# A change to a kernel

A Trainium2 kernel in raw Bass. Each change is traced through the code before it is run; then its result is given, and at the end why.

## The inputs

From the reference program:

~~~python
D_MODEL = 1024
BATCH = 1
SEQ = 1024
DEPTH = 1
EPS = 1e-6
RWKV_HEADS = 8
RWKV_HEAD_DIM = 64
D_RWKV = RWKV_HEADS * RWKV_HEAD_DIM
DECAY_LORA = 64
AAA_LORA = 64
GATE_LORA = 128
LN_X_EPS = 64e-5
MLA_HEADS = 8
QK_NOPE_DIM = 64
QK_ROPE_DIM = 32
QK_HEAD_DIM = QK_NOPE_DIM + QK_ROPE_DIM
V_HEAD_DIM = 64
D_MLA = MLA_HEADS * V_HEAD_DIM
Q_LORA = 256
KV_LORA = 128
ROPE_THETA = 10000.0
Q_BLOCK = 128
RWKV_COLS = 3 * D_RWKV + DECAY_LORA + AAA_LORA + GATE_LORA
MLA_COLS = Q_LORA + KV_LORA + QK_ROPE_DIM
N_BRANCHES = 2
D_IN = RWKV_COLS + MLA_COLS + N_BRANCHES * D_MODEL
D_BRANCH = 512
N_GROUPS = 4
EXPERTS_PER_GROUP = 8
N_EXPERTS = N_GROUPS * EXPERTS_PER_GROUP
TOP_K = 2
D_EXPERT = 256
kernel_name = "hybrid_rwkv7_mla_hmoe_adaln_block"
~~~

The reference program's inputs, by name, type and shape:

~~~text
x: float32 [1, 1024, 1024]
c: float32 [1, 1024]
positions: int32 [1, 1024]
w_ada: float32 [1, 1024, 6144]
b_ada: float32 [1, 6144]
g_norm_mix: float32 [1, 1024]
w_in: float32 [1, 1024, 4256]
mu_shift: float32 [1, 1792]
w0: float32 [1, 512]
w_decay_up: float32 [1, 64, 512]
a0: float32 [1, 512]
w_a_up: float32 [1, 64, 512]
w_g_up: float32 [1, 128, 512]
k_k: float32 [1, 512]
k_a: float32 [1, 512]
r_k: float32 [1, 8, 64]
ln_x_w: float32 [1, 512]
ln_x_b: float32 [1, 512]
g_q_a: float32 [1, 256]
w_uq: float32 [1, 256, 768]
g_kv_a: float32 [1, 128]
w_ukv: float32 [1, 128, 1024]
q_norm: float32 [1, 96]
k_norm: float32 [1, 96]
w_branch: float32 [1, 2, 512, 1024]
w_out: float32 [1, 1024, 1024]
g_norm_ffn: float32 [1, 1024]
w_router_group: float32 [1, 1024, 4]
b_router_group: float32 [1, 4]
w_router_expert: float32 [1, 1024, 32]
b_router_expert: float32 [1, 32]
w_e_gate: float32 [1, 32, 1024, 256]
w_e_up: float32 [1, 32, 1024, 256]
w_e_down: float32 [1, 32, 256, 1024]
~~~

## The kernel

This version passes the check below. Parts that the changes do not touch are left out, as marked.

~~~python
import math
from contextlib import ExitStack, contextmanager
import numpy as np
import concourse.bass as bass
from concourse import mybir
P = 128
D = 1024
SEQ = 1024
KD = D // P
NT = SEQ // P
EPS = 1e-6
HEADS = 8
N = 64
D_RWKV = HEADS * N
CT = D_RWKV // P
# ... lines 16 to 22 left out
NE, NG, EPG, FE = 32, 4, 8, 256
B = 3
NW = 3
NBLK = 48
SURE = 2 * SEQ // P
CHUNK = 64
LEVELS = [2, 4, 8, 16, 32]
DECAY = -math.exp(-0.5)
f32r = mybir.dt.float32r
f32 = mybir.dt.float32
i32 = mybir.dt.int32
u32 = mybir.dt.uint32
ALU = mybir.AluOpType
ACT = mybir.ActivationFunctionType
# ... lines 37 to 43 stand in the diff
    _at += _w
NCONST = _at
# ... lines 46 to 60 stand in the diff
    put("ones", 1.0)
    put("keep", np.broadcast_to(t % CHUNK != 0, (P, P)))
    put("freq", (10000.0 ** (-(np.arange(0, ROPE, 2) / ROPE)))[None, :])
    put("iota", np.arange(NBLK + 1)[None, :])
    put("id64", s % N == t[:, :N])
    put("thr", (np.arange(8) * P)[None, :])
    return c
PCOL = {}
_at = 0
for _name, _w in (("mu", RT), ("w0", CT), ("a0", CT), ("k_k", CT), ("k_a", CT), ("r_k", CT), ("ln_w", CT), ("ln_b", CT)):
    PCOL[_name] = (_at, _at + _w)
    _at += _w
NPCOL = _at
def lay_out(inputs):
    a = {n: np.asarray(v) for n, v in inputs.items()}
    o = dict(a)
    cols = [a[n].reshape(-1, P).T for n in
            ("mu_shift", "w0", "a0", "k_k", "k_a", "r_k", "ln_x_w", "ln_x_b")]
    o["pcol"] = np.concatenate(cols, 1)
# ... lines 80 to 86 left out
    o["w_router"] = np.concatenate([a["w_router_group"][0], a["w_router_expert"][0]], 1)\
        .reshape(KD, P, NG + NE).transpose(1, 0, 2)
    o["b_router"] = np.concatenate([a["b_router_group"], a["b_router_expert"]], 1)
    o["qk_gain"] = np.concatenate([a["q_norm"], a["k_norm"]], 1)
# ... lines 91 to 112 left out
def build(nc, x, c, w_ada, b_ada, g_norm_mix, g_norm_ffn, w_decay_up, w_a_up, w_g_up, g_q_a, w_uq, g_kv_a,
# ... lines 114 to 124 left out
    with ctx:
        def sb(st, name, shape, dt=f32):
            return st.enter_context(nc.sbuf_tensor(name, shape, dt))
# ... lines 128 to 152 left out
        ps = ctx.enter_context(nc.psum_tensor("ps", [P, 8, 512], f32))
        cst = sb(ctx, "cst", [P, NCONST])
# ... lines 155 to 159 left out
        YTM = sb(ctx, "YTM", [P, CT, SEQ])
# ... lines 161 to 170 left out
        def C(name):
            a, b = CONST[name]
            return cst[:, a:b]
# ... lines 174 to 179 left out
        class Rows:
# ... lines 181 to 195 left out
            def replicate(self, eng):
                eng.tensor_copy(self.crep[:], csig[:].unsqueeze(2).broadcast_to([P, KD, P])).then_inc(self.rep_s, 1)
# ... lines 198 to 217 left out
        with phase() as st:
# ... lines 219 to 226 left out
            with nc.Block() as block:
                @block.sync
                def _(sp):
# ... lines 230 to 232 left out
                    for dst, src in ((brow, b_ada[:, 0:2 * D]), (gmix, g_norm_mix)):
                        sp.dma_start(dst[:], src.broadcast_to(list(dst.shape))).then_inc(b_in, 16)
# ... lines 235 to 271 left out
        with phase() as st:
            hh = sb(st, "hh", [P, KD, SEQ], f32r)
# ... lines 274 to 292 left out
            with nc.Block() as block:
# ... lines 294 to 321 left out
                def _(act):
# ... lines 323 to 337 left out
                    for t in range(NT):
# ... lines 339 to 341 left out
                        for g in range(2):
                            act.wait_ge(tr, 2 * t + g + 1)
                            ks = slice(4 * g, 4 * g + 4)
# ... lines 345 to 423 left out
                def _(pe):
# ... lines 425 to 435 left out
                    for t in range(NT):
# ... lines 437 to 439 left out
                        for g in range(2):
# ... lines 441 to 444 left out
                            m.then_inc(tr, 1)
# ... lines 446 to 449 left out
                    def column_tile(b):
                        for n in range(2):
                            at = slice(n * 512, (n + 1) * 512)
# ... lines 453 to 473 left out
        with phase() as st:
# ... lines 475 to 482 left out
            with nc.Block() as block:
# ... lines 484 to 536 left out
                def _(pe):
                    pe.wait_ge(up_in, 32)
                    pe.wait_ge(low, 2)
                    for c_ in range(CT):
                        for j, (w, src, done) in enumerate(((wup[0:64], Z(WA)[0:64], dec),
# ... lines 542 to 544 left out
                            for n in range(2):
                                m = nc.tensor.matmul(ps[:, 2 * j + n], w[:, c_ * P:(c_ + 1) * P],
                                                     src[:, n * 512:(n + 1) * 512], start=True, stop=True)
                            m.then_inc(up_mm, 1)
                    for c_ in range(CT):
# ... lines 550 to 554 left out
                        for n in range(2):
                            m = nc.tensor.matmul(ps[:, 6 + n], C("heads"), sq[:, c_ % 2, n * 512:(n + 1) * 512],
                                                 start=True, stop=True)
                        m.then_inc(ss_mm, 1)
                    pe.wait_ge(dec, CT)
                    pe.wait_ge(a_done, CT)
                    rows2.products(pe, 0, CH * KD)
        yrow = YTM[:].rearrange("p c (t n) -> p (c t) n", n=D_RWKV)
        with phase() as st:
            cum = sb(st, "cum", [P, CT, P])
            ex = sb(st, "ex", [P, 4, CT, P])
            nr = sb(st, "nr", [P, CT, 2, P])
            bd = sb(st, "bd", [P, CT, P])
            kd = sb(st, "kd", [P, CT, P])
# ... lines 569 to 583 stand in the diff
            def tok_rows(i, h):
# ... lines 585 to 593 stand in the diff
            NL = len(LEVELS)
# ... lines 595 to 603 stand in the diff
                    def prepare(z, zseq):
                        nc.gpsimd.tensor_copy(vst[:], z(V0)[:, :, zseq]).then_inc(sm["vst"], 1)
                        nc.gpsimd.tensor_tensor(rk[:], z(R0)[:, :, zseq], z(K0)[:, :, zseq], ALU.mult)\
                          .then_inc(sm["pmul"], 1)
                    def ahead(i):
                        n = SEQ + 1
# ... lines 610 to 616 stand in the diff
                        zseq = bass.ds(j * P + 1, P)
                        pool.wait_ge(over, j + 1)
                        wait("ex", 1)
                        nc.gpsimd.tensor_tensor(ce[:, 0], aa[:, :, seq], ex[:, 3], ALU.mult).then_inc(sm["pmul"], 1)
                        nc.gpsimd.tensor_tensor(ce[:, 1], zT[:, K0:K0 + CT, zseq], ex[:, 3], ALU.mult)\
                          .then_inc(sm["pmul"], 1)
                        wait("ex", 2)
                        for ch in range(2):
                            end = ex[:, 0, :, (ch + 1) * CHUNK - 1:(ch + 1) * CHUNK]
                            nc.gpsimd.tensor_tensor(dg[:, ch], C("id64").unsqueeze(1).broadcast_to([P, CT, N]),
# ... lines 627 to 647 stand in the diff
                        prepare(ahead, zseq)
                @block.scalar
                def _(act):
                    def exponentials():
                        nc.scalar.activation(ex[:, 2:4], ex[:, 2:4], ACT.Exp).then_inc(sm["ex"], 1)
                        nc.scalar.activation(ex[:, 0], cum[:], ACT.Exp).then_inc(sm["ex"], 1)
# ... lines 654 to 660 stand in the diff
                        nc.scalar.activation(tok[:].rearrange("p a c n -> p (a c n)"),
                                             ps[:, 1:4].rearrange("p a n -> p (a n)"), ACT.Copy).then_inc(sm["tok"], 1)
# ... lines 663 to 680 stand in the diff
                                exponentials()
                        for c_ in range(2):
# ... lines 683 to 693 stand in the diff
                    lw_next = lw_pad[:, P:].rearrange("p (c n) -> p c n", c=CT)
                    def scans(lw_, seq):
                        for c_ in range(CT):
                            nc.vector.tensor_tensor_scan(cum[:, c_], C("keep"),
                                                         lw_[:, c_, seq], 0.0, ALU.mult, ALU.add)\
                              .then_inc(sm["cum"], 1)
                    def exponents(before):
                        nc.vector.tensor_tensor(ex[:, 2], cum[:], before, ALU.subtract).then_inc(sm["pre"], 1)
                        end = chunks(cum[:])[:, :, CHUNK - 1:CHUNK]
                        nc.vector.tensor_tensor(chunks(ex[:, 3]), end.broadcast_to([P, 2 * CT, CHUNK]),
                                                chunks(cum[:]), ALU.subtract).then_inc(sm["pre"], 1)
# ... lines 705 to 711 stand in the diff
                        zseq = bass.ds(j * P + 1, P)
                        wait("ex", 1)
                        nc.vector.scalar_tensor_tensor(nr[:, :, 0], kk[:, :, seq], -1.0, ex[:, 2], ALU.mult, ALU.mult)\
                          .then_inc(sm["mul"], 1)
                        wait("ex", 2)
                        nc.vector.tensor_tensor(nr[:, :, 1], zT[:, R0:R0 + CT, zseq], ex[:, 0], ALU.mult)\
                          .then_inc(sm["mul"], 1)
                        wait("ex", 3)
# ... lines 720 to 734 stand in the diff
                        scans(lw_next, seq)
                        wait("cum", PER["cum"] + CT)
                        exponents(lw_next[:, :, seq])
# ... lines 738 to 773 stand in the diff
                            for c_ in range(CT):
                                m = nc.tensor.transpose(ps[:, bank, c_ * P:(c_ + 1) * P], src[:, c_], C("ident"))
                            m.then_inc(sm["tr"], 1)
                        wait("vst", 1)
                        four_transposes(3, vst)
                        wait("pmul", 1)
                        for c_ in range(CT):
                            m = nc.tensor.matmul(ps[:, 4, c_ * P:(c_ + 1) * P], headrk[:, c_], rk[:, c_],
                                                 start=True, stop=True)
                        m.then_inc(sm["bon"], 1)
                        wait("mul", 1)
                        four_transposes(0, nr[:, :, 0])
                        wait("pmul", 3)
# ... lines 787 to 815 stand in the diff
                                    wait("t0_ev", g + 1)
                                else:
# ... lines 818 to 881 stand in the diff
                        wait("st_ev", 2)
                        pe.sem_inc(over, 1)
        kst.close()
        with phase() as st:
            wg = sb(st, "wg", [P, D_RWKV])
            yc = sb(st, "yc", [P, NT, D_RWKV])
            sq = sb(st, "sq4", [P, 2, D_RWKV])
            mean = sb(st, "mean", [P, NT * HEADS])
            var = sb(st, "var", [P, NT * HEADS])
            part = sb(st, "part", [P, 2, CT, P])
            yT = sb(st, "yT", [P, CT, SEQ])
            gffn = sb(st, "gffn", [1, D])
            rows4 = Rows(st, 4 * D, 4)
            wg_in, cent, sq_s, var_s, root, yn, tr, gm, aff, fin, y_out, dch = sems(
                st, "wg_in", "cent", "sq_s", "var_s", "root4", "yn", "tr4", "gm4", "aff", "fin4", "y_out4", "dch4")
            def by_head(ap):
                return ap.rearrange("p (h n) -> p h n", n=N)
            with nc.Block() as block:
# ... lines 900 to 909 left out
                def _(dve):
                    link = Chain(dve, dch)
                    for t in range(NT):
                        hs = slice(t * HEADS, (t + 1) * HEADS)
# ... lines 914 to 926 left out
                    nc.vector.tensor_scalar(var[:], var[:], 1.0 / N, LN_EPS, ALU.mult, ALU.add).then_inc(var_s, 1)
                    dve.wait_ge(root, 1)
                    link(nc.vector.reciprocal(var[:], var[:]))
                    for t in range(NT + 2):
                        if t < NT:
                            hs = slice(t * HEADS, (t + 1) * HEADS)
# ... lines 933 to 954 left out
                def _(act):
# ... lines 956 to 962 left out
                    for t in range(NT):
                        act.wait_ge(tr, t + 1)
# ... lines 965 to 970 left out
                def _(pe):
# ... lines 972 to 974 left out
                    for t in range(NT):
# ... lines 976 to 982 left out
                        m.then_inc(tr, 1)
# ... lines 984 to 990 left out
        with ExitStack() as st5:
            qkT = sb(st5, "qkT", [P, QK, SEQ])
            vv = sb(st5, "vv", [P, NT, HEADS, N])
            with phase() as st:
# ... lines 995 to 1019 left out
                with nc.Block() as block:
                    @block.sync
                    def _(sp):
                        sp.dma_start(zm[:].rearrange("p t n -> p (t n)"), zm_dram).then_inc(m_in, 16)
                        sp.dma_start(posi[:], pos).then_inc(m_in, 16)
                        sp.dma_start(g_row[:].rearrange("p a n -> p (a n)"),
                                     qk_gain.broadcast_to([P, 2 * QKD])).then_inc(m_in, 16)
                        sp.dma_start(g_lat[:, 0:Q_LORA], g_q_a.broadcast_to([P, Q_LORA])).then_inc(m_in, 16)
                        sp.dma_start(g_lat[:, Q_LORA:], g_kv_a.broadcast_to([P, KV_LORA])).then_inc(m_in, 16)
# ... lines 1029 to 1032 left out
                        for a_ in range(free.shape[0]):
                            sp.dma_start(free[a_], zrow[:].unsqueeze(1).broadcast_to([P, 8, D])).then_inc(z_out, 16)
                        sp.wait_ge(z_out, 16 * free.shape[0])
                    @block.gpsimd
                    def _(pool):
# ... lines 1038 to 1044 left out
                        def rope_keys(t):
                            if t >= QB:
                                pool.wait_ge(trq, 4 * (t - QB + 1))
                            nc.gpsimd.tensor_copy(
                                qk[:, t % QB, HEADS:, N:QKD],
                                zm[:, t, Q_LORA + KV_LORA:].unsqueeze(1).broadcast_to([P, HEADS, ROPE])).then_inc(pe_ev, 1)
# ... lines 1051 to 1113 left out
                    def _(dve):
# ... lines 1115 to 1122 left out
                        for i, shift in enumerate((0.0, 0.25)):
# ... lines 1124 to 1127 left out
                            src = ang[:]
                            for part_ in two_pi_parts():
                                link(nc.vector.scalar_tensor_tensor(trig[:, i], turns[:], -part_, src,
                                                                    ALU.mult, ALU.add))
                                src = trig[:, i]
# ... lines 1133 to 1241 left out
            with phase() as st:
# ... lines 1243 to 1254 left out
                with nc.Block() as block:
                    @block.tensor
                    def _(pe):
                        def scores(n):
# ... lines 1259 to 1261 left out
                            bank = 2 * (n % 2)
# ... lines 1263 to 1267 left out
                            at = (i % 4) * P
                            o = ps[:, bank + i // 4, at:at + P]
                            nc.tensor.matmul(o, q, kT_[:, i * P:(i + 1) * P], start=True, stop=False)
                            nc.tensor.matmul(o, C("ident"), C("causal"), start=False, stop=True).then_inc(s_mm, 1)
# ... lines 1272 to 1310 left out
                    def _(act):
                        for n, (h, i) in enumerate(items):
# ... lines 1313 to 1315 left out
                            bank = 2 * (n % 2)
# ... lines 1317 to 1326 left out
                    def _(dve):
                        def peak(n):
                            h, i = items[n]
                            dve.wait_ge(s_mm, n + 1)
                            bank = 2 * (n % 2)
# ... lines 1332 to 1364 left out
        with phase() as st:
            M = alias("M", [P, 2, KD, SEQ])
            G = sb(st, "G", [P, 2, KD, SEQ])
            hs = alias("hs", [P, 2, KD, SEQ])
# ... lines 1369 to 1373 left out
            hh, hl = hs[:, 0], hs[:, 1]
# ... lines 1375 to 1378 left out
            PIECE = 2
# ... lines 1380 to 1392 left out
            with nc.Block() as block:
                @block.sync
                def _(sp):
                    def gate_weights(i, br):
                        src = w_gates[bass.ds(i + br * KD, 1)].rearrange("a p k n -> (a p) (k n)")
                        sp.dma_start(wraw[:, br], src).then_inc(w_in[br], 16)
                    def branch_weights(i, b):
                        src = w_br[bass.ds(i, 1)].rearrange("a p b k n -> (a p) (b k n)")
                        sp.dma_start(wraw[:, b], src).then_inc(w_in[b], 16)
                    gate_weights(0, 0)
                    for j in range(KD // PIECE):
                        rows = slice(PIECE * j, PIECE * (j + 1))
# ... lines 1405 to 1424 left out
                def _(pe):
                    def gate_tile(i, br, first):
# ... lines 1427 to 1429 left out
                        for k in range(KD):
# ... lines 1431 to 1433 left out
                            for n in range(2):
                                at = slice(n * 512, (n + 1) * 512)
# ... lines 1436 to 1443 left out
                    def branch_tile(i, b, first):
                        pe.wait_ge(w_lo, 2 * i + (b + 1 + N_GATES))
                        for br, mov in enumerate(((yh, yl), (vh, v_lo7))):
# ... lines 1447 to 1452 left out
                            for n in range(2):
                                at = slice(n * 512, (n + 1) * 512)
# ... lines 1455 to 1465 left out
                    for t in range(NT):
                        if t >= 4:
                            pe.wait_ge(o_ev, t - 3)
                        rows = slice(t * P, (t + 1) * P)
                        for k in range(KD):
# ... lines 1471 to 1473 left out
                            for n in range(2):
                                at = slice(n * 512, (n + 1) * 512)
# ... lines 1476 to 1479 left out
                def _(act):
# ... lines 1481 to 1484 left out
                    for j in range(KD // PIECE):
                        rows = slice(PIECE * j, PIECE * (j + 1))
# ... lines 1487 to 1505 left out
                    def merged(i):
                        act.wait_ge(m_add, i + 1)
                        src, dst = (g[:, bass.ds(i, 1)].rearrange("p a n -> p (a n)") for g in (G[:, 0], mh))
# ... lines 1509 to 1524 left out
                def _(dve):
# ... lines 1526 to 1529 left out
                    for j in range(KD // PIECE):
                        rows = slice(PIECE * j, PIECE * (j + 1))
# ... lines 1532 to 1584 left out
        with phase() as st:
# ... lines 1586 to 1601 left out
            both = sb(st, "both", [P, NT, NE])
# ... lines 1603 to 1614 left out
            with nc.Block() as block:
# ... lines 1616 to 1664 left out
                def _(dve):
# ... lines 1666 to 1688 left out
                    G, E = lg[:, :, 0:NG], lg[:, :, NG:]
# ... lines 1690 to 1774 left out
                    nc.tensor.matmul(ps[:, 6, 0:NT * NE], C("before"), sel, start=True, stop=True)
# ... lines 1776 to 1842 left out
                                last = nc.tensor.transpose(ps[:, g, j * P:(j + 1) * P], rows[:, 4 * g + j], C("ident"))
# ... lines 1844 to 1850 left out
                            last = nc.tensor.transpose(ps[:, 4, k * P:(k + 1) * P], hrows[:, k], C("ident"))
# ... lines 1852 to 1963 left out
            rows = sb(st, "rows", [P, 2 * NT, D])
# ... lines 1965 to 2009 left out
~~~

## The check

Each version is built for the chip and then run in the instruction-level simulator with its race detector on. The run must end, and the outputs must be finite and agree with the reference within bounds. A version can fail by a data race, a semaphore race, a deadlock, NaN or inf, wrong values, a read of memory that it has not written, or a refusal by the build. The simulator fills memory that was never written with NaN and refuses most reads of bytes that still belong to an earlier tile.

## Change 1, to the kernel above

~~~diff
--- before.py
+++ after.py
@@ -37,7 +37,7 @@
 AX = mybir.AxisListType
 CONST = {}
 _at = 0
-for _name, _w in (("ident", P), ("mask4", 4 * P), ("up1", P), ("offt", len(LEVELS) * P), ("causal", P),
+for _name, _w in (("ident", P), ("mask4", 4 * CHUNK), ("up1", CHUNK), ("offt", len(LEVELS) * CHUNK), ("causal", P),
                   ("heads", P), ("before", P), ("ones", P), ("keep", P), ("freq", 16), ("iota", NBLK + 1),
                   ("thr", 8), ("id64", N)):
     CONST[_name] = (_at, _at + _w)
@@ -46,15 +46,14 @@
 def const_table():
     c = np.zeros((P, NCONST), np.float32)
     s, t = np.arange(P)[:, None], np.arange(P)[None, :]
-    same = s // CHUNK == t // CHUNK
     def put(name, v):
         a, b = CONST[name]
         c[:, a:b] = v
     put("ident", s == t)
-    before, upto = (s < t) & same, (s <= t) & same
-    put("mask4", np.concatenate([before, upto, before, upto], 1))
-    put("up1", (s // 2 == t // 2) & (s < t))
-    put("offt", np.concatenate([(s // (2 * b) == t // (2 * b)) & (s // b < t // b) for b in LEVELS], 1))
+    sc, tc = s % CHUNK, t[:, :CHUNK]
+    put("mask4", np.concatenate([sc < tc, sc <= tc, sc < tc, sc <= tc], 1))
+    put("up1", (sc // 2 == tc // 2) & (sc < tc))
+    put("offt", np.concatenate([(sc // (2 * b) == tc // (2 * b)) & (sc // b < tc // b) for b in LEVELS], 1))
     put("causal", np.where(t <= s, 0.0, -1e30))
     put("heads", s // N == t // N)
     put("before", s < t)
@@ -569,15 +568,15 @@
             ce = sb(st, "ce", [P, 2, CT, P])
             tok = sb(st, "tok", [P, 3, CT, P])
             nb = sb(st, "nb", [P, HEADS, 2, N])
-            mats = sb(st, "mats", [P, HEADS, 4, P])
-            off = sb(st, "off", [P, 2, 4, P])
-            xx = ce[:].rearrange("p a c n -> p (a c) n")
-            tt = sb(st, "tt", [P, HEADS, 2, P])
+            mats = sb(st, "mats", [P, HEADS, 4, CHUNK])
+            off = sb(st, "off", [P, 2, 4, CHUNK])
+            xx = ce[:, 0].rearrange("p c (h n) -> p (c h) n", n=CHUNK)
+            tt = sb(st, "tt", [P, HEADS, 2, CHUNK])
             wu = sb(st, "wu", [P, HEADS, 2, N])
             pt = sb(st, "pt", [P, CT, P])
-            mt = sb(st, "mt", [P, 2, CT, P])
+            mt = sb(st, "mt", [P, 2, CT, N])
             rk = sb(st, "rk", [P, CT, P])
-            S = sb(st, "S", [P, 2, CT, P])
+            S = sb(st, "S", [P, 2, CT, N])
             headrk = zT[:, WA, 0:CT * P].rearrange("p (c n) -> p c n", c=CT)
             dg = zT[:, WA, 512:1024].rearrange("p (h c n) -> p h c n", c=CT, h=2)
             vst = sb(st, "vst", [P, CT, P])
@@ -585,9 +584,9 @@
                 return tok[:, i, h // 2, 64 * (h % 2):64 * (h % 2) + 64]
             def v_rows(h):
                 return tok_rows(2, h)
-            PER = dict(cum=4, pre=2, ex=3, vst=1, mul=4, pmul=3, tr=4, tok=1, nb=1, pair=8, pair_ev=8, t0=4, t0_mm=2,
+            PER = dict(cum=4, pre=2, ex=3, vst=1, mul=4, pmul=3, tr=4, tok=1, nb=1, pair=4, pair_ev=4, t0=4, t0_mm=2,
                        t0_ev=2, off=10, x=10, x_ev=10, t=10, t_ev=10, bv=1, bv_ev=1, wu=2, wu_ev=2, pt=1, pt_ev=1,
-                       mr=1, mt_ev=2, dg=2, st=2, st_ev=2, y=1, y_ev=1, bon=1, bon_ev=1)
+                       mr=1, mt_ev=1, dg=2, st=2, st_ev=2, y=1, y_ev=1, bon=1, bon_ev=1)
             sm = {n: sem(st, "r_" + n) for n in PER}
             init = sem(st, "r_init")
             over = sem(st, "r_over")
@@ -595,9 +594,15 @@
             assert PER["off"] == 2 * NL
             def head(h):
                 return h // 2, slice(64 * (h % 2), 64 * (h % 2) + 64)
+            def chunks_first(ap):
+                return ap.rearrange("p c (h n) -> p h c n", n=CHUNK)
             def chunks(ap):
                 return ap.rearrange("p c (h n) -> p (c h) n", n=CHUNK)
-            XB, DB = (0, 3), (1, 4)
+            XB, DB = (0, 1), (2, 3)
+            PAIR = ((5, 6), (7, 4))
+            YB = (2, 3)
+            CHROWS = (slice(0, CHUNK), slice(CHUNK, P))
+            by_parity = mats[:].rearrange("p (c two) k n -> p two c (k n)", two=2)
             with nc.Block() as block:
                 @block.gpsimd
                 def _(pool):
@@ -610,7 +615,7 @@
                         return zT[:].rearrange("p a n -> p (a n)")[:, i * n + P:(i + CT) * n + P]\
                             .rearrange("p (a n) -> p a n", n=n)
                     prepare(lambda i: zT[:, i:i + CT], slice(1, P + 1))
-                    with pool.Fori(0, NT) as j:
+                    for j in range(NT):
                         def wait(name, n):
                             pool.wait_ge(sm[name], j * PER[name] + n)
                         seq = bass.ds(j * P, P)
@@ -627,21 +632,22 @@
                                                     end.broadcast_to([P, CT, N]), ALU.mult).then_inc(sm["dg"], 1)
                         for g in range(2):
                             hs = slice(4 * g, 4 * g + 4)
-                            wait("pair_ev", 4 * g + 4)
+                            wait("pair_ev", 2 * g + 2)
                             nc.gpsimd.tensor_tensor(tt[:, hs, 1], mats[:, hs, 0],
-                                                    C("up1").unsqueeze(1).broadcast_to([P, 4, P]), ALU.mult)\
+                                                    C("up1").unsqueeze(1).broadcast_to([P, 4, CHUNK]), ALU.mult)\
                               .then_inc(sm["t0"], 1)
                             wait("t0", 2 * g + 1)
                             nc.gpsimd.tensor_tensor(tt[:, hs, 1], tt[:, hs, 1],
-                                                    C("ident").unsqueeze(1).broadcast_to([P, 4, P]), ALU.add)\
+                                                    C("id64").unsqueeze(1).broadcast_to([P, 4, CHUNK]), ALU.add)\
                               .then_inc(sm["t0"], 1)
                         for l in range(NL):
-                            a = CONST["offt"][0] + l * P
+                            a = CONST["offt"][0] + l * CHUNK
                             for g in range(2):
                                 if l:
                                     wait("x", 2 * (l - 1) + g + 1)
                                 nc.gpsimd.tensor_tensor(off[:, g], mats[:, 4 * g:4 * g + 4, 0],
-                                                        cst[:, a:a + P].unsqueeze(1).broadcast_to([P, 4, P]), ALU.mult)\
+                                                        cst[:, a:a + CHUNK].unsqueeze(1)
+                                                        .broadcast_to([P, 4, CHUNK]), ALU.mult)\
                                   .then_inc(sm["off"], 1)
                         wait("tr", 1)
                         wait("bon_ev", 1)
@@ -654,7 +660,7 @@
                         nc.scalar.activation(ex[:, 1], cum[:], ACT.Exp, scale=-1.0).then_inc(sm["ex"], 1)
                     act.wait_ge(sm["pre"], 2)
                     exponentials()
-                    with act.Fori(0, NT) as j:
+                    for j in range(NT):
                         def wait(name, n):
                             act.wait_ge(sm[name], j * PER[name] + n)
                         wait("tr", 4)
@@ -663,18 +669,20 @@
                         nc.scalar.activation(nb[:, :, 0], ps[:, 0].rearrange("p (h n) -> p h n", n=N), ACT.Copy)\
                            .then_inc(sm["nb"], 1)
                         wait("bv", 1)
-                        nc.scalar.activation(nb[:, :, 1], ps[:, 6].rearrange("p (h n) -> p h n", n=N), ACT.Copy)\
+                        nc.scalar.activation(nb[:, :, 1], ps[:, 4].rearrange("p (h n) -> p h n", n=N), ACT.Copy)\
                            .then_inc(sm["bv_ev"], 1)
                         for g in range(2):
                             wait("t0_mm", g + 1)
                             nc.scalar.activation(tt[:, 4 * g:4 * g + 4, 0],
-                                                 ps[:, XB[g]].rearrange("p (h n) -> p h n", n=P), ACT.Copy)\
+                                                 ps[:, XB[g], 0:4 * CHUNK].rearrange("p (h n) -> p h n", n=CHUNK),
+                                                 ACT.Copy)\
                                .then_inc(sm["t0_ev"], 1)
                         for l in range(NL):
                             for g in range(2):
                                 wait("x", 2 * l + g + 1)
                                 nc.scalar.activation(xx[:, 4 * g:4 * g + 4],
-                                                     ps[:, XB[g]].rearrange("p (h n) -> p h n", n=P), ACT.Copy)\
+                                                     ps[:, XB[g], 0:4 * CHUNK].rearrange("p (h n) -> p h n", n=CHUNK),
+                                                     ACT.Copy)\
                                    .then_inc(sm["x_ev"], 1)
                             if l == 0:
                                 wait("pre", PER["pre"] + 2)
@@ -683,11 +691,11 @@
                             wait("st", c_ + 1)
                             if c_ == 1:
                                 wait("y", 1)
-                            nc.scalar.activation(S[:, 1 - c_].rearrange("p c n -> p (c n)"), ps[:, 4 + c_], ACT.Copy).then_inc(sm["st_ev"], 1)
+                            nc.scalar.activation(S[:, 1 - c_].rearrange("p c n -> p (c n)"), ps[:, 6 + c_, 0:CT * N],
+                                                 ACT.Copy).then_inc(sm["st_ev"], 1)
                 @block.vector
                 def _(dve):
                     nc.vector.memset(S[:], 0.0).then_inc(init, 1)
-                    nc.vector.memset(mt[:], 0.0).then_inc(init, 1)
                     for c_ in range(CT):
                         nc.vector.tensor_scalar(headrk[:, c_], C("heads"), PC("r_k", c_), None, ALU.mult)\
                           .then_inc(init, 1)
@@ -705,7 +713,7 @@
                     scans(lw, slice(0, P))
                     dve.wait_ge(sm["cum"], CT)
                     exponents(lw[:, :, 0:P])
-                    with dve.Fori(0, NT) as j:
+                    for j in range(NT):
                         def wait(name, n):
                             dve.wait_ge(sm[name], j * PER[name] + n)
                         seq = bass.ds(j * P, P)
@@ -720,15 +728,18 @@
                         nc.vector.tensor_tensor(bd[:], aa[:, :, seq], ex[:, 1], ALU.mult).then_inc(sm["mul"], 1)
                         nc.vector.tensor_tensor(kd[:], zT[:, K0:K0 + CT, zseq], ex[:, 1], ALU.mult)\
                           .then_inc(sm["mul"], 1)
-                        for h in range(HEADS):
-                            wait("pair", h + 1)
-                            nc.vector.tensor_tensor(mats[:, h].rearrange("p a n -> p (a n)"), ps[:, 5 + h % 3],
-                                                    C("mask4"), ALU.mult).then_inc(sm["pair_ev"], 1)
                         wait("bon", 1)
                         wait("vst", 1)
                         nc.vector.tensor_tensor(zT[:, V0:V0 + CT, zseq], vst[:],
                                                 ps[:, 4].rearrange("p (c n) -> p c n", c=CT), ALU.mult)\
                           .then_inc(sm["bon_ev"], 1)
+                        for g in range(2):
+                            for hp in range(2):
+                                wait("pair", 2 * g + hp + 1)
+                                nc.vector.tensor_tensor(by_parity[:, hp, 2 * g:2 * g + 2],
+                                                        ps[:, PAIR[g][hp]].rearrange("p (c m) -> p c m", c=2),
+                                                        C("mask4").unsqueeze(1).broadcast_to([P, 2, 4 * CHUNK]),
+                                                        ALU.mult).then_inc(sm["pair_ev"], 1)
                         wait("mul", 4)
                         wait("pmul", 3)
                         wait("dg", 2)
@@ -738,36 +749,31 @@
                         for l in range(NL):
                             for g in range(2):
                                 wait("t", 2 * l + g + 1)
-                                hs = slice(4 * g, 4 * g + 4)
-                                nc.vector.tensor_tensor(tt[:, hs].rearrange("p h a n -> p (h a n)"),
-                                                        tt[:, hs].rearrange("p h a n -> p (h a n)"),
-                                                        ps[:, DB[g]:DB[g] + 2].rearrange("p a n -> p (a n)"), ALU.add)\
-                                  .then_inc(sm["t_ev"], 1)
+                                ks = slice(0, 2) if l < NL - 1 else slice(1, 2)
+                                now = tt[:, 4 * g:4 * g + 4, ks]
+                                add = ps[:, DB[g]].rearrange("p (h a n) -> p h a n", h=4, a=2)[:, :, ks]
+                                nc.vector.tensor_tensor(now, now, add, ALU.add).then_inc(sm["t_ev"], 1)
                         for g in range(2):
                             wait("wu", g + 1)
                             nc.vector.tensor_copy(wu[:, 4 * g:4 * g + 4].rearrange("p h a n -> p (h a n)"),
                                                   ps[:, XB[g]]).then_inc(sm["wu_ev"], 1)
                         wait("dg", 2)
                         wait("mr", 1)
-                        for i in range(2):
-                            half = slice(64 * i, 64 * i + 64)
-                            for ch in range(2):
-                                m = nc.vector.tensor_tensor(
-                                    mt[half, ch, :, half],
-                                    ps[half, 1 + ch].rearrange("p (c n) -> p c n", c=CT)[:, :, half],
-                                    dg[half, ch], ALU.add)
-                            m.then_inc(sm["mt_ev"], 1)
+                        nc.vector.tensor_tensor(mt[:].rearrange("p a c n -> p a (c n)"), ps[:, 4:6, 0:CT * N],
+                                                dg.rearrange("p a c n -> p a (c n)"), ALU.add).then_inc(sm["mt_ev"], 1)
                         wait("pt", 1)
-                        nc.vector.tensor_tensor(pt[:], ps[:, 7].rearrange("p (c n) -> p c n", c=CT), nr[:, :, 1],
-                                                ALU.add).then_inc(sm["pt_ev"], 1)
+                        nc.vector.tensor_tensor(chunks_first(pt[:]),
+                                                ps[:, 0:2, 0:CT * CHUNK].rearrange("p a (c n) -> p a c n", c=CT),
+                                                chunks_first(nr[:, :, 1]), ALU.add).then_inc(sm["pt_ev"], 1)
                         wait("y", 1)
-                        nc.vector.tensor_copy(yrow[:, bass.ds(j, 1)].rearrange("p a n -> p (a n)"), ps[:, 6])\
+                        nc.vector.tensor_copy(yrow[:, bass.ds(j, 1)].rearrange("p a (c h n) -> p (a h) c n", c=CT, n=N),
+                                              ps[:, 2:4, 0:CT * N].rearrange("p h (c n) -> p h c n", c=CT))\
                           .then_inc(sm["y_ev"], 1)
                 @block.tensor
                 def _(pe):
-                    pe.wait_ge(init, 2 + CT)
+                    pe.wait_ge(init, 1 + CT)
                     pe.sem_inc(over, 1)
-                    with pe.Fori(0, NT) as j:
+                    for j in range(NT):
                         def wait(name, n):
                             pe.wait_ge(sm[name], j * PER[name] + n)
                         def four_transposes(bank, src):
@@ -787,29 +793,36 @@
                         four_transposes(1, ce[:, 0])
                         four_transposes(2, ce[:, 1])
                         wait("mul", 4)
+                        for c_ in range(CT):
+                            g = c_ // 2
+                            if c_ == 2:
+                                wait("bon_ev", 1)
+                            for i, src in enumerate((bd, kd)):
+                                for hp in range(2):
+                                    half = slice(64 * hp, 64 * hp + 64)
+                                    for rows in CHROWS:
+                                        at = (c_ % 2) * 4 * CHUNK + i * 2 * CHUNK
+                                        m = nc.tensor.matmul(
+                                            ps[rows, PAIR[g][hp], at:at + 2 * CHUNK]
+                                            .rearrange("p (a n) -> p a n", a=2),
+                                            src[half, c_, rows], nr[half, c_, :, rows], start=True, stop=True)
+                                    if c_ % 2 and i:
+                                        m.then_inc(sm["pair"], 1)
+                        wait("tok", 1)
+                        wait("pair_ev", 4)
                         for h in range(HEADS):
-                            c_, half = head(h)
-                            if h >= 3:
-                                wait("pair_ev", h - 2)
-                            bank = ps[:, 5 + h % 3]
-                            both = nr[half, c_].rearrange("p a n -> p (a n)")
-                            nc.tensor.matmul(bank[:, 0:2 * P], bd[half, c_], both, start=True, stop=True)
-                            nc.tensor.matmul(bank[:, 2 * P:4 * P], kd[half, c_], both, start=True, stop=True)\
-                              .then_inc(sm["pair"], 1)
-                        wait("tok", 1)
-                        wait("pair_ev", HEADS)
-                        for h in range(HEADS):
-                            m = nc.tensor.matmul(ps[:, 6, h * N:(h + 1) * N], mats[:, h, 2], v_rows(h),
-                                                 start=True, stop=True)
+                            for rows in CHROWS:
+                                m = nc.tensor.matmul(ps[rows, 4, h * N:(h + 1) * N], mats[rows, h, 2], v_rows(h)[rows],
+                                                     start=True, stop=True)
                         m.then_inc(sm["bv"], 1)
                         wait("nb", 1)
                         for g in range(2):
                             wait("t0", 2 * g + 2)
                             for h in range(4):
-                                m = nc.tensor.transpose(ps[:, XB[g], h * P:(h + 1) * P], tt[:, 4 * g + h, 1],
-                                                        C("ident"))
+                                for rows in CHROWS:
+                                    m = nc.tensor.matmul(ps[rows, XB[g], h * CHUNK:(h + 1) * CHUNK],
+                                                         tt[rows, 4 * g + h, 1], C("id64")[rows], start=True, stop=True)
                             m.then_inc(sm["t0_mm"], 1)
-                        wait("bon_ev", 1)
                         for l in range(NL):
                             for g in range(2):
                                 if l == 0:
@@ -818,64 +831,87 @@
                                     wait("t_ev", 2 * (l - 1) + g + 1)
                                 wait("off", 2 * l + g + 1)
                                 for h in range(4):
-                                    m = nc.tensor.matmul(ps[:, XB[g], h * P:(h + 1) * P], off[:, g, h],
-                                                         tt[:, 4 * g + h, 0], start=True, stop=True)
+                                    for rows in CHROWS:
+                                        m = nc.tensor.matmul(ps[rows, XB[g], h * CHUNK:(h + 1) * CHUNK],
+                                                             off[rows, g, h], tt[rows, 4 * g + h, 0],
+                                                             start=True, stop=True)
                                 m.then_inc(sm["x"], 1)
                             for g in range(2):
                                 wait("x_ev", 2 * l + g + 1)
                                 for h in range(4):
-                                    o = ps[:, DB[g] + h // 2, (h % 2) * 2 * P:(h % 2) * 2 * P + 2 * P]
+                                    o = ps[:, DB[g], h * 2 * CHUNK:(h + 1) * 2 * CHUNK]
                                     hh = 4 * g + h
-                                    nc.tensor.matmul(o[:, 0:P], tt[:, hh, 1], xx[:, hh], start=True, stop=True)
-                                    m = nc.tensor.matmul(o[:, P:2 * P], xx[:, hh], tt[:, hh, 1], start=True, stop=True)
+                                    if l < NL - 1:
+                                        for rows in CHROWS:
+                                            nc.tensor.matmul(o[rows, 0:CHUNK], tt[rows, hh, 1], xx[rows, hh],
+                                                             start=True, stop=True)
+                                    for rows in CHROWS:
+                                        m = nc.tensor.matmul(o[rows, CHUNK:], xx[rows, hh], tt[rows, hh, 1],
+                                                             start=True, stop=True)
                                 m.then_inc(sm["t"], 1)
                         wait("bv_ev", 1)
                         for g in range(2):
                             wait("t_ev", 2 * (NL - 1) + g + 1)
                             for h in range(4):
-                                m = nc.tensor.matmul(ps[:, XB[g], h * P:(h + 1) * P], tt[:, 4 * g + h, 1],
-                                                     nb[:, 4 * g + h].rearrange("p a n -> p (a n)"),
-                                                     start=True, stop=True)
+                                for rows in CHROWS:
+                                    m = nc.tensor.matmul(ps[rows, XB[g], h * P:(h + 1) * P], tt[rows, 4 * g + h, 1],
+                                                         nb[rows, 4 * g + h].rearrange("p a n -> p (a n)"),
+                                                         start=True, stop=True)
                             m.then_inc(sm["wu"], 1)
                         wait("wu_ev", 2)
                         for h in range(HEADS):
-                            o = ps[:, 6, h * N:(h + 1) * N]
-                            nc.tensor.matmul(o, mats[:, h, 1], wu[:, h, 1], start=(h == 0), stop=False,
-                                             skip_group_check=True)
-                            nc.tensor.matmul(o, mats[:, h, 3], v_rows(h), start=False, stop=False,
-                                             skip_group_check=True)
-                        for ch in range(2):
-                            rows = slice(64 * ch, 64 * ch + 64)
-                            for h in range(HEADS):
-                                c_, half = head(h)
-                                at = slice(c_ * P + 64 * (h % 2), c_ * P + 64 * (h % 2) + 64)
-                                nc.tensor.matmul(ps[half, 1 + ch, at], wu[rows, h, 0], tok_rows(0, h)[rows],
-                                                 start=True, stop=True)
-                                nc.tensor.matmul(ps[half, 4 + ch, at], tok_rows(0, h)[rows], wu[rows, h, 1],
-                                                 start=(h < 2), stop=False, skip_group_check=True)
-                                m = nc.tensor.matmul(ps[half, 4 + ch, at], tok_rows(1, h)[rows], v_rows(h)[rows],
-                                                     start=False, stop=False, skip_group_check=True)
+                            c_, half = head(h)
+                            at = slice(c_ * N, (c_ + 1) * N)
+                            for rows in CHROWS:
+                                nc.tensor.matmul(ps[rows, YB[h % 2], at], mats[rows, h, 1], wu[rows, h, 1],
+                                                 start=(c_ == 0), stop=False, skip_group_check=True)
+                            for rows in CHROWS:
+                                nc.tensor.matmul(ps[rows, YB[h % 2], at], mats[rows, h, 3], v_rows(h)[rows],
+                                                 start=False, stop=False, skip_group_check=True)
+                        for c_ in range(CT):
+                            at = slice(c_ * N, (c_ + 1) * N)
+                            for ch, rows in enumerate(CHROWS):
+                                for h in (2 * c_, 2 * c_ + 1):
+                                    half = head(h)[1]
+                                    nc.tensor.matmul(ps[half, 4 + ch, at], wu[rows, h, 0], tok_rows(0, h)[rows],
+                                                     start=True, stop=True)
+                            for ch, rows in enumerate(CHROWS):
+                                for h in (2 * c_, 2 * c_ + 1):
+                                    half = head(h)[1]
+                                    nc.tensor.matmul(ps[half, 6 + ch, at], tok_rows(0, h)[rows], wu[rows, h, 1],
+                                                     start=(c_ == 0), stop=False, skip_group_check=True)
+                            for ch, rows in enumerate(CHROWS):
+                                for h in (2 * c_, 2 * c_ + 1):
+                                    half = head(h)[1]
+                                    m = nc.tensor.matmul(ps[half, 6 + ch, at], tok_rows(1, h)[rows], v_rows(h)[rows],
+                                                         start=False, stop=False, skip_group_check=True)
                         m.then_inc(sm["mr"], 1)
-                        for h in range(HEADS):
-                            c_, half = head(h)
-                            m = nc.tensor.matmul(ps[half, 7, c_ * P:(c_ + 1) * P], wu[:, h, 0], mats[:, h, 1],
-                                                 start=True, stop=True)
+                        for c_ in range(CT):
+                            for ch, rows in enumerate(CHROWS):
+                                for h in (2 * c_, 2 * c_ + 1):
+                                    half = head(h)[1]
+                                    m = nc.tensor.matmul(ps[half, ch, c_ * CHUNK:(c_ + 1) * CHUNK], wu[rows, h, 0],
+                                                         mats[rows, h, 1], start=True, stop=True)
                         m.then_inc(sm["pt"], 1)
-                        wait("mt_ev", 2)
+                        wait("mt_ev", 1)
                         pe.wait_ge(over, j + 1)
                         for ch in range(2):
                             if ch == 1:
                                 wait("st_ev", 1)
-                            for c_ in range(CT):
-                                m = nc.tensor.matmul(ps[:, 4 + ch, c_ * P:(c_ + 1) * P], mt[:, ch, c_], S[:, ch, c_],
-                                                     start=False, stop=(c_ == CT - 1), skip_group_check=True)
+                            for h in range(HEADS):
+                                c_, half = head(h)
+                                m = nc.tensor.matmul(ps[half, 6 + ch, c_ * N:(c_ + 1) * N], mt[half, ch, c_],
+                                                     S[half, ch, c_], start=False, stop=(c_ == CT - 1),
+                                                     skip_group_check=True)
                             m.then_inc(sm["st"], 1)
                             if ch == 0:
                                 wait("pt_ev", 1)
-                            rows = slice(64 * ch, 64 * ch + 64)
-                            for c_ in range(CT):
-                                m = nc.tensor.matmul(ps[rows, 6, c_ * P:(c_ + 1) * P], pt[:, c_, rows], S[:, ch, c_],
-                                                     start=False, stop=(c_ == CT - 1), skip_group_check=True)
+                            rows = CHROWS[ch]
+                            for h in range(HEADS):
+                                c_, half = head(h)
+                                m = nc.tensor.matmul(ps[rows, YB[h % 2], c_ * N:(c_ + 1) * N], pt[half, c_, rows],
+                                                     S[half, ch, c_], start=False, stop=(c_ == CT - 1),
+                                                     skip_group_check=True)
                             if ch == 1:
                                 m.then_inc(sm["y"], 1)
                         wait("y_ev", 1)
~~~

### Trace

1. The diff in order.
 - Constants: `mask4`, `up1`, `offt` shrink to 64-wide blocks indexed by `s % CHUNK`.
 - Tiles `mats`, `off`, `tt`, `mt`, `S` halve in width; `xx` becomes 8x64 over `ce[:, 0]`.
 - `PER`: `pair`/`pair_ev` 8→4, `mt_ev` 2→1. Banks: `XB=(0,1)`, `DB=(2,3)`, `PAIR=((5,6),(7,4))`, `YB=(2,3)`.
 - The four `Fori` loops become `range(NT)`.
 - Pool: `pair_ev` thresholds, `id64` instead of `ident`.
 - ACT: bv from bank 4, narrower `tt`/`xx` copies, `S` from banks 6 and 7.
 - DVE: the `mt` memset is dropped, bon moves before the pair masks, and the `mt` evacuations merge.
 - PE: every chunk matmul is split over `CHROWS`, and `init` is awaited at 1+CT.

2. Constants. `sc` is [128,1] and `tc` is [1,64], so each block is [128,64]. `mask4` is 4x64=256 columns, `offt` 5x64=320, both matching their widths. `id64` is `s % N == t`, an identity in either 64-row half. `same` and `upto` are gone; the printed later `put` lines use only `s`, `t`.

3. Pair products. Is each column written and counted once? For c_=0, i=0: columns 0:128; i=1: 128:256; c_=1: 256:512. Both 64-row output halves are written, from `src[half, c_, rows]` (64x64) and `nr[half, c_, :, rows]` (64x2x64). Increments fall at c_=1, i=1, hp=0 and hp=1, then at c_=3: four. DVE waits 2g+hp+1 = 1,2,3,4 and reads `PAIR[g][hp]` into `by_parity[:, hp, 2g:2g+2]`, heads 2c+hp. The four k blocks keep the order bd·nr0, bd·nr1, kd·nr0, kd·nr1 that `mask4` expects. Pool's 2g+2 covers heads 4g..4g+3. The counts agree.

4. Bank 4 carries bon, then pair g=1 hp=1, then bv, then mr. Is each reuse held? Before c_=2 stands `wait("bon_ev", 1)`. bv follows `wait("pair_ev", 4)`. mr follows `wait("bv_ev", 1)`. The next trip's bon comes after `wait("mt_ev", 1)`. DVE now does bon before masking and needs only `bon` and `vst`, which PE and Pool give without any pair result, so no cycle arises. All four uses of bank 4 are fenced.

5. Row tiles. The Trainium skill's PSUM page says matmuls from different row tiles of one tiling mode into one bank × quadrant collide. Pair: the row tile is hp, and hp selects the bank. bv, t0, x, t, wu and first Y: row tile `rows` writes output `rows`, so tiles 0 and 64 land in different quadrants. mr, pt and the outer products use banks 4+ch, ch, 6+ch, the row tile being ch. Final state matmuls: row tile `half` writes `half`. Final Y: row tile `half` goes to bank `YB[h % 2]`.
 That page also quotes AWS more broadly, that different row tiles cannot share a bank at one time; its measurements find different quadrants of a bank clean between engines, and the row-tile collision at one bank × quadrant. The diagonal pairs stay on separate quadrants.

6. Do row tiles change on a live bank? Bank 2, partitions 64:128: first Y from row tile 64, last Y from row tile 0. Between them is `wait("mt_ev", 1)`, which needs `mr`, issued after the first Y; matmuls complete in program order. Banks 6 and 7 get the same fence. Banks 0 and 1 go from wu to pt behind `wait("wu_ev", 2)`.

7. Accumulation bits. For Y, `start=(c_ == 0)` holds for h=0 (bank 2) and h=1 (bank 3), each on both halves. c_=1..3 write fresh columns with cleared bits, overwriting first, then adding `mats[...,3]`, then pt·S. Banks 6 and 7: both halves start at c_=0, before any adding matmul there. mr uses start=True at disjoint columns with nothing accumulating. Each quadrant starts once.

8. Unwritten PSUM? `ps[:, 4:6, 0:256]`, `ps[:, 0:2, 0:256]`, `ps[:, 2:4, 0:256]` and `ps[:, 6+c_, 0:256]` are each covered by four 64-column blocks on both halves. At l=4 only the second `DB` half is written, and DVE then takes `ks = slice(1, 2)`. wu reads only `tt[..., 1]`. No unwritten column is read.

9. The dropped memset. Formerly `mt` had zero off-diagonal blocks; now all of [P,2,4,64] is written in one add, and `S` is still zeroed. `init` receives 1+4=5 increments and PE waits 1+CT=5.

10. Inverse loop. Can banks be overwritten early? XB 0 and 1 held transposes, drained by `tok` and `nb`, both awaited; DB 2 and 3 were drained by `tok`. At level l, x waits t_ev of l-1, and t waits x_ev of l. At l=0, x waits `t0_ev`. Increments stay 10 for each. `xx` over `ce[:, 0]` is written after x, which follows the transposes that read `ce`; Pool's next write waits `over`, which follows `st_ev` 2. The reads are ordered.

11. The unrolled loop. Trip 0: waits at n. Trip 3: pair waits 13..16 against four increments per trip. Trip 7: 29..32, total 32. Within trip 7 `prepare(ahead, ...)` reads offset P+897..P+1024 of 1025-long rows, running into the next row's columns 0:128, as the register loop did; for V0 the row layout is in unprinted lines. `wait` binds each current j when called.

12. Evacuations. `pt`: PSUM [P,2(ch),4(c),64] against `chunks_first`, the same order. `y`: destination `(c h n)` to (h, c, n), head 2c+h, matches `YB[h % 2]`. Does `(a h)` merge with strides 512 and 64? a has size 1, so the address set is well defined; the Trainium skill does not say how the builder treats it. Each DVE op has one PSUM input.

13. State copies. S[:,1] is written at st 1. S[:,0] is written after y, whose matmuls read it at ch=0. The next trip starts after y_ev and st_ev 2.

14. Nothing traced leads to a fault. The riskiest access is the reuse of bank 4 for pair products over bon; `wait("bon_ev", 1)` at c_=2 closes it. Residual doubts are diagonal row tiles sharing a bank and the size-1 merge. The forecast is a pass.

Verdict before the run: it passes the check (chance of passing: 80 in 100).

### Result

The version passed the check. It also gave the right result on a Trainium2 chip.

## Why change 1 passed

A near version deadlocked:

~~~text
DeadlockException: Deadlock detected!
simulate(): machine quiescent with 6 timeline(s) still parked — deadlock:
  Core 0: PE waits for DVE, DVE waits for PE.
  The program has branches, so an instruction said to be still to come may never run.
  Core 0: PE is stuck at I-2246 (EventSemaphore, just before kernel.py:903): r_mt_ev (Sem210) is 1 and must be >= 2. DVE I-1712 (TensorTensor, kernel.py:762) adds 1 on each pass of its loop, and DVE is stuck in that loop at I-8666.
  Core 0: DVE is stuck at I-8666 (FusedRegOps, just before kernel.py:769): r_y (Sem214) is 0 and must be >= 1. PE I-2280 (Matmult, kernel.py:912) would add 1, but comes 32 instructions after I-2246, where PE is stuck.
[cut]
~~~

From that version to this one (the hunks that bear on the fault; 10 others are left out):

~~~diff
--- before.py
+++ after.py
@@ -760,13 +760,13 @@
                         wait("dg", 2)
                         wait("mr", 1)
-                        nc.vector.tensor_tensor(mt[:].rearrange("p a c n -> p a (c n)"), ps[:, 1:3, 0:CT * N],
+                        nc.vector.tensor_tensor(mt[:].rearrange("p a c n -> p a (c n)"), ps[:, 4:6, 0:CT * N],
                                                 dg.rearrange("p a c n -> p a (c n)"), ALU.add).then_inc(sm["mt_ev"], 1)
                         wait("pt", 1)
                         nc.vector.tensor_tensor(chunks_first(pt[:]),
-                                                ps[:, 0:8:7, 0:CT * CHUNK].rearrange("p a (c n) -> p a c n", c=CT),
+                                                ps[:, 0:2, 0:CT * CHUNK].rearrange("p a (c n) -> p a c n", c=CT),
                                                 chunks_first(nr[:, :, 1]), ALU.add).then_inc(sm["pt_ev"], 1)
                         wait("y", 1)
                         nc.vector.tensor_copy(yrow[:, bass.ds(j, 1)].rearrange("p a (c h n) -> p (a h) c n", c=CT, n=N),
-                                              ps[:, 3:7:3, 0:CT * N].rearrange("p h (c n) -> p h c n", c=CT))\
+                                              ps[:, 2:4, 0:CT * N].rearrange("p h (c n) -> p h c n", c=CT))\
                           .then_inc(sm["y_ev"], 1)
                 @block.tensor
@@ -891,8 +891,8 @@
                                 for h in (2 * c_, 2 * c_ + 1):
                                     half = head(h)[1]
-                                    m = nc.tensor.matmul(ps[half, 7 * ch, c_ * CHUNK:(c_ + 1) * CHUNK], wu[rows, h, 0],
+                                    m = nc.tensor.matmul(ps[half, ch, c_ * CHUNK:(c_ + 1) * CHUNK], wu[rows, h, 0],
                                                          mats[rows, h, 1], start=True, stop=True)
                         m.then_inc(sm["pt"], 1)
-                        wait("mt_ev", 2)
+                        wait("mt_ev", 1)
                         pe.wait_ge(over, j + 1)
                         for ch in range(2):
~~~

The change folds the `mt` evacuation into one DVE instruction. The old loop added `mt_ev` twice a trip (once per `i`). Now `nc.vector.tensor_tensor(mt[:]...)` with `.then_inc(sm["mt_ev"], 1)` adds it once, and `PER` says `mt_ev=1`. PE's `wait("mt_ev", 1)` asks for `j * 1 + 1`: 1 on the first trip, 8 on the last, exactly what DVE has added by then.

The near version merged the add but kept `wait("mt_ev", 2)`. Its message shows the cost: `r_mt_ev (Sem210) is 1 and must be >= 2`. DVE I-1712 had made its single increment and gone on to `wait("y", 1)`, with `r_y (Sem214) is 0`. The `y` increment, PE I-2280, comes 32 instructions after I-2246, where PE is stuck. The two engines wait on each other.

The same line orders data too. It keeps PE from reading `mt`, for the products with `S` that it adds into banks 6 and 7, before DVE has formed `mt`; the outer products go into those banks before this wait.

The deciding rule is in the code and confirmed by the message: a threshold within a trip must not exceed the increments its producer can make before it waits for something that the consumer does only after the wait with that threshold. The other printed lines that differ move banks, and the message blames none of them. Ten hunks are not printed; the message shows only that DVE was still in a loop in the near version.

The trace in hindsight. No step that bears on the result is false; the "every" in step 1 is too wide, since the matmuls of `mt` with `S` are split by head half and not over `CHROWS`, as step 5 has it. Steps 3, 4 and 6 carry the pass: pair counts, reuse of bank 4, and the `wait("mt_ev", 1)` fence.

One gap remains. The near version's fault is the `mt_ev` count, and step 6 leans on that wait without setting its threshold against DVE's one increment; step 11 counts only `pair`. Step 1 lists `mt_ev` 2→1 and step 12 discusses the evacuations without that count.

The doubts step 14 leaves, row tiles sharing a bank diagonally and the size-1 merge, are met by this run: the build took the merge, and the chip run gave the right result. That is no guarantee that row tiles never collide. Step 11 marks the V0 row layout as unprinted.

To carry over. When a change merges several incremented instructions into one, recount that semaphore's increments per trip against both its per-trip constant and every wait threshold on it, and see whether the producer next waits on the same consumer.
